# A change to a kernel

A Trainium2 kernel in raw Bass. Each change is traced through the code before it is run; then its result is given, and at the end why.

## The inputs

From the reference program:

~~~python
D_MODEL = 1024
BATCH = 1
SEQ = 256
DEPTH = 2
N_MIXERS = 2
D_FF = 2816
NORM_EPS = 1e-6
N_NORMS = 6
MACARON_WEIGHT = 0.5
GLA_HEADS = 4
GLA_DK = D_MODEL // 2
GLA_DV = D_MODEL
GLA_HK = GLA_DK // GLA_HEADS
GLA_HV = GLA_DV // GLA_HEADS
GLA_RANK = 16
GLA_GATE_NORMALIZER = 16.0
GLA_CHUNK = 64
GLA_IN = 2 * GLA_DK + 2 * GLA_DV + GLA_RANK
SSD_EXPAND = 2
SSD_DI = SSD_EXPAND * D_MODEL
SSD_HEADDIM = 64
SSD_HEADS = SSD_DI // SSD_HEADDIM
SSD_STATE = 128
SSD_GROUPS = 8
SSD_HPG = SSD_HEADS // SSD_GROUPS
SSD_CONV = 4
SSD_CHUNK = 64
SSD_CONV_DIM = SSD_DI + 2 * SSD_GROUPS * SSD_STATE
SSD_IN = SSD_DI + SSD_CONV_DIM + SSD_HEADS
kernel_name = 'hybrid_gla_ssd_macaron_sandwich'
_drawn_inputs = setup_inputs
def setup_inputs(seed: int = 0) -> dict:
    key = jax.random.key(seed)
    ks = jax.random.split(key, 20)
    f32 = jnp.float32
    n_gla = (DEPTH + 1) // 2
    n_ssd = DEPTH // 2
    def nrm(k, shape, scale):
        return jax.random.normal(k, shape, f32) * scale
    x = nrm(ks[0], (BATCH, SEQ, D_MODEL), 1.0)
    ffn_w_gate = nrm(ks[1], (DEPTH, 2, D_MODEL, D_FF), D_MODEL ** -0.5)
    ffn_w_up = nrm(ks[2], (DEPTH, 2, D_MODEL, D_FF), D_MODEL ** -0.5)
    ffn_w_down = nrm(ks[3], (DEPTH, 2, D_FF, D_MODEL), D_FF ** -0.5)
    norm_gain = 1.0 + nrm(ks[4], (DEPTH, N_NORMS, D_MODEL), 0.05)
    gla_w_in = nrm(ks[5], (n_gla, D_MODEL, GLA_IN), D_MODEL ** -0.5)
    gla_w_gk2 = nrm(ks[6], (n_gla, GLA_RANK, GLA_DK), GLA_RANK ** -0.5)
    gla_b_gk = nrm(ks[7], (n_gla, GLA_DK), 0.1)
    gla_norm = 1.0 + nrm(ks[8], (n_gla, GLA_DV), 0.05)
    gla_w_out = nrm(ks[9], (n_gla, GLA_DV, D_MODEL), GLA_DV ** -0.5)
    ssd_w_in = nrm(ks[10], (n_ssd, D_MODEL, SSD_IN), D_MODEL ** -0.5)
    ssd_conv_w = nrm(ks[11], (n_ssd, SSD_CONV, SSD_CONV_DIM), SSD_CONV ** -0.5)
    ssd_conv_b = nrm(ks[12], (n_ssd, SSD_CONV_DIM), 0.05)
    dt0 = jnp.exp(jax.random.uniform(ks[13], (n_ssd, SSD_HEADS), f32, math.log(1e-3), math.log(0.1)))
    ssd_dt_bias = dt0 + jnp.log(-jnp.expm1(-dt0))
    ssd_A_log = jnp.log(jax.random.uniform(ks[14], (n_ssd, SSD_HEADS), f32, 1.0, 16.0))
    ssd_D = 1.0 + nrm(ks[15], (n_ssd, SSD_HEADS), 0.1)
    ssd_norm = 1.0 + nrm(ks[16], (n_ssd, SSD_DI), 0.05)
    ssd_w_out = nrm(ks[17], (n_ssd, SSD_DI, D_MODEL), SSD_DI ** -0.5)
    return {'x': x, 'ffn_w_gate': ffn_w_gate, 'ffn_w_up': ffn_w_up, 'ffn_w_down': ffn_w_down,
            'norm_gain': norm_gain, 'gla_w_in': gla_w_in, 'gla_w_gk2': gla_w_gk2, 'gla_b_gk': gla_b_gk,
            'gla_norm': gla_norm, 'gla_w_out': gla_w_out, 'ssd_w_in': ssd_w_in, 'ssd_conv_w': ssd_conv_w,
            'ssd_conv_b': ssd_conv_b, 'ssd_dt_bias': ssd_dt_bias, 'ssd_A_log': ssd_A_log, 'ssd_D': ssd_D,
            'ssd_norm': ssd_norm, 'ssd_w_out': ssd_w_out}
def setup_inputs(seed=0):
    import zlib
    import numpy as np
    out = dict(_drawn_inputs(seed))
    spreads = {}
    factors = {}
    for name, (base, spread) in spreads.items():
        noise = np.random.default_rng([zlib.crc32(name.encode()), seed]).standard_normal(out[name].shape)
        drawn = base * np.exp(spread * noise) if base else spread * noise
        out[name] = __import__('jax').numpy.asarray(drawn.astype(out[name].dtype))
    for name, factor in factors.items():
        out[name] = (out[name] * factor).astype(out[name].dtype)
    return out
~~~

## The kernel

This version passes the check below. Parts that the changes do not touch are left out, as marked.

~~~python
from contextlib import ExitStack
import concourse.bass as bass
from concourse import mybir
ALU = mybir.AluOpType
ACT = mybir.ActivationFunctionType
F32 = mybir.dt.float32
F32R = mybir.dt.float32r
I32 = mybir.dt.int32
P = 128
T = 256
NT = T // P
D = 1024
KD = D // P
D_FF = 2816
UW = 256
UNIT = KD * UW
NF = D_FF // UW
EPS = 1e-6
CH = 64
HPG = 4
HD = 64
GLA_H = 4
GLA_RANK = 16
SSD_G = 8
SSD_H = 32
DI = 2048
CONV = 4
# ... lines 28 to 34 stand in the diff
NPH = len(PHASES)
def uses_in(kind, slot):
    if kind == "ffn":
        return NF if slot < 3 else 0
    return GLA_H if kind == "gla" else SSD_G
def used_before(phase, slot):
# ... lines 41 to 46 stand in the diff
    body(0, True, False, False)
    body(1, True, True, False)
# ... lines 49 to 58 left out
    def start(self, ins):
        self.k += 1
        ins.then_inc(self.sem, 1)
# ... lines 62 to 64 left out
        self.before = self.base + self.k
# ... lines 66 to 69 left out
def trunk(nc, x, ffn_w_gate, ffn_w_up, ffn_w_down, norm_gain, gla_w_in, gla_w_gk2, gla_b_gk,
          gla_norm, gla_w_out, ssd_w_in, ssd_conv_w, ssd_conv_b, ssd_dt_bias, ssd_A_log, ssd_D,
          ssd_norm, ssd_w_out, out):
    with ExitStack() as ctx:
        def sb(name, shape, dt=F32):
            return ctx.enter_context(nc.sbuf_tensor(name, shape, dt))
# ... lines 76 to 79 left out
        xres = sb("xres", [P, NT, D])
        xT = sb("xT", [P, KD, 2, T], F32R)
        hT = sb("hT", [P, 2, 2, T], F32R)
        exps = sb("exps", [P, 4096])
        scr = sb("scr", [P, 2, 2048])
        gpost = sb("gpost", [P, D])
# ... lines 86 to 106 left out
        pcol = sb("pcol", [P, 2, P])
        xtok = scr[:, 0, 0:512].rearrange("p (t n) -> p t n", t=NT)
        st = scr[:, 0, 512:1280].rearrange("p (c n) -> p c n", c=3)
        bcb = scr[:, 0, 1280:1664]
        prow = zs[:, 0, 0:2 * P].rearrange("p (a n) -> p a n", a=2)
        lrw = exps[:, 0:KD * GLA_RANK].rearrange("p (k n) -> p k n", k=KD)
        wgk = xdt[0:GLA_RANK, :, :].rearrange("p t n -> p (t n)")
        lrT = dx[0:GLA_RANK, 0, :]
        lrt = sb("lrt", [P, NT, GLA_RANK])
# ... lines 116 to 127 stand in the diff
        GG0, GS0, GB0 = 32, 40, 56
        loaded = [sem(f"loaded{s}") for s in range(4)]
        hi_done = [sem(f"hi_done{s}") for s in range(4)]
        lo_done = [sem(f"lo_done{s}") for s in range(4)]
        tile_mm = [sem(f"tile_mm{s}") for s in range(4)]
# ... lines 133 to 137 left out
        dve_step = sem("dve_step")
        sq_post, sq_pre = sem("sq_post"), sem("sq_pre")
        root_post, root_pre = sem("root_post"), sem("root_pre")
        sqrt_ready = sem("sqrt_ready")
        xg_done = sem("xg_done")
        post_read = sem("post_read")
        x_ready, xn_ready = sem("x_ready"), sem("xn_ready")
# ... lines 145 to 147 left out
        gate_sum, silu_g, h_done, h_hi, hT_ready = (sem(n) for n in (
# ... lines 149 to 153 left out
        ssd_mm, ssd_dve, ssd_act, ssd_r = sem("ssd_mm"), sem("ssd_dve"), sem("ssd_act"), sem("ssd_r")
        p1_out, p2_out, p3_out = sem("p1_out"), sem("p2_out"), sem("p3_out")
# ... lines 156 to 167 left out
        def _(sp):
# ... lines 169 to 172 left out
            def load_cols(slot, w, col, count):
                dst = raw[:, slot, :].rearrange("p (k n) -> p k n", k=KD)
                src = cols(w, at(col))
                if count is not None:
                    sp.wait_ge(lo_done[slot], count)
                for h in (1, 0):
                    ks = slice(h * KD // 2, (h + 1) * KD // 2)
                    sp.dma_start(dst[:, ks, :], src[:, ks, :]).then_inc(loaded[slot], 16)
            def load_two(slot, w, col0, col1, count):
                dst = raw[:, slot, :].rearrange("p (k c n) -> p k c n", k=KD, c=2)
                starts = at(col0), at(col1)
                sp.wait_ge(lo_done[slot], count)
                for c, col in enumerate(starts):
                    sp.dma_start(dst[:, :, c, :], cols(w, col, P)).then_inc(loaded[slot], 16)
            def load_rows(slot, w, row, count):
                dst = raw[:, slot, :].rearrange("p (j n) -> p j n", j=2)
                starts = at(row), at(row + P)
                if count is not None:
                    sp.wait_ge(lo_done[slot], count)
                for j in (1, 0):
                    sp.dma_start(dst[:, j, :], w[bass.ds(starts[j], P), :]).then_inc(loaded[slot], 16)
            for t in range(NT):
                sp.dma_start(xres[:, t, :], x[0, t * P:(t + 1) * P, :]).then_inc(x_in, 16)
# ... lines 196 to 253 left out
            for t in range(NT):
                sp.wait_ge(x_ready, NPH * NT - NT + t + 1)
                sp.dma_start(out[0, t * P:(t + 1) * P, :], xres[:, t, :]).then_inc(stored, 16)
            sp.wait_ge(stored, 16 * NT)
        @block.gpsimd
        def _(pool):
            step = Links(pool, consts)
            def norm_gain_product(b):
# ... lines 262 to 266 left out
                pool.tensor_tensor(out=NORMED[:, 0, :], in0=xres[:, 0, :], in1=gpre[:, :], op=ALU.mult).then_inc(xg_done, 1)
            pool.dma_start(gpre[:, :], gain_row(0)).then_inc(gpre_in, 16)
            step(pool.memset(ident[:, :], 0.0))
            step(pool.affine_select(out=ident[:, :], in_=ident[:, :], compare_op=ALU.not_equal, fill=1.0, base=0,
# ... lines 271 to 277 stand in the diff
            step(pool.memset(prow[:, 1, :], 0.0))
            rows = "(t c) -> t c"
            for dst, src in (
                    (prow[:, 0, :], ssd_conv_w[0].rearrange("k (t c) -> (k t) c", c=P)),
                    (prow[0:32, 1, :], ssd_conv_b[0].rearrange(rows, c=P)),
                    (prow[GG0:GG0 + 8, 1, :], gla_norm[0].rearrange(rows, c=P)),
                    (prow[GS0:GS0 + 16, 1, :], ssd_norm[0].rearrange(rows, c=P)),
                    (prow[GB0:GB0 + 4, 1, :], gla_b_gk[0].rearrange(rows, c=P)),
# ... lines 286 to 291 left out
                pool.dma_start(dst, src).then_inc(params_in, 16)
# ... lines 293 to 305 left out
            def side_products(g, proj, scan, outp):
                if not scan:
                    return
                G = groups_before("ssd")
# ... lines 310 to 325 left out
            for b in range(NPH):
# ... lines 327 to 329 left out
                if b > 0:
                    pool.dma_start(gpost[:, :], gain_row(2 * b + 1)).then_inc(gpost_in, 16)
                if b + 1 < NPH:
                    pool.dma_start(gpre[:, :], gain_row(2 * b + 2)).then_inc(gpre_in, 16)
# ... lines 334 to 343 stand in the diff
                    pool.wait_ge(ssd_dve, SSD_WEIGHTS)
                    pool.wait_ge(ssd_mm, 5)
                    pipeline(pool, SSD_G, side_products)
        @block.scalar
        def _(act):
            def hi(slot, count):
                act.wait_ge(loaded[slot], (count + 1) * 32)
                if not (isinstance(count, int) and count == 0):
                    act.wait_ge(tile_mm[slot], count * 2)
                act.activation(ws[:, slot, 0, :], raw[:, slot, :], ACT.Copy).then_inc(hi_done[slot], 1)
            def low_halves(slot, count, banks, done):
                for c in range(2):
                    act.wait_ge(tile_mm[slot], count * 2 + c + 1)
                    act.activation(lo2[:, c, :], ps[:, banks + c, T:2 * T], ACT.Copy).then_inc(done, 1)
            def tiles_out(slot, count, banks, outs, done):
                for c in range(2):
                    act.wait_ge(tile_mm[slot], count * 2 + c + 1)
                    act.activation(outs[c], ps[:, banks + c, 0:T], ACT.Copy).then_inc(done, 1)
# ... lines 362 to 379 stand in the diff
                    if b == 0:
                        act.wait_ge(x_in, 16 * NT)
# ... lines 382 to 387 stand in the diff
                        act.activation(xT[:, 4 * q:4 * q + 4, 0, t * P:(t + 1) * P],
                                       ps[:, A + 2 * t + q, :].rearrange("p (k n) -> p k n", k=4),
                                       ACT.Copy).then_inc(xT_hi, 1)
            def ffn(ph):
                f = ffns_before(ph) * NF * 2
                n0 = [used_before(ph, s) for s in range(4)]
                last = ph == NPH - 1
                def body(i, split_next):
                    low_halves(SLOT_GATE, i + n0[SLOT_GATE], A, gate_lo)
# ... lines 397 to 414 left out
            def gla_start(n0):
# ... lines 416 to 425 left out
                act.activation(et, et, ACT.Exp, scale=-1.0).then_inc(gla_act, 1)
                act.wait_ge(gla_act, 1)
                act.activation(et, et, ACT.Ln, bias=1.0).then_inc(gla_act, 1)
# ... lines 429 to 433 left out
                act.activation(exps[:, 1024:2048], dm, ACT.Exp, scale=-nrm).then_inc(gla_act, 1)
                act.activation(exps[:, 3072:4096], de, ACT.Exp, scale=nrm).then_inc(gla_act, 1)
                act.activation(exps[:, 0:1024], dm, ACT.Exp, scale=nrm).then_inc(gla_act, 1)
                act.activation(exps[:, 2048:3072], b16, ACT.Exp, scale=nrm).then_inc(gla_act, 1)
                act.activation(edl[:, 0, 0:16], b16.rearrange("p (n i) -> p n i", i=CH)[:, :, CH - 1], ACT.Exp,
                               scale=nrm).then_inc(gla_act, 1)
                hi(SLOT_P2, n0[SLOT_P2] + 1)
                tiles_out(SLOT_P3, n0[SLOT_P3], C, [vs[:, t, :] for t in range(2)], p3_out)
            def ssd_start(n0):
# ... lines 443 to 447 left out
                act.activation(dtv[:, TB, :, :], dtv[:, TB, :, :], ACT.Exp, scale=-1.0).then_inc(ssd_act, 1)
                tiles_out(SLOT_P1, n0[SLOT_P1], A, [feat[:, c, CONV - 1:] for c in range(2)], p1_out)
                hi(SLOT_P3, n0[SLOT_P3])
# ... lines 451 to 454 left out
                tiles_out(SLOT_P2, n0[SLOT_P2], A, [feat[:, 2 + c, CONV - 1:] for c in range(2)], p2_out)
                for k in range(4):
                    act.wait_ge(ssd_dve, SSD_WEIGHTS + k + 1)
                    act.activation(exps[:, k * 1024:(k + 1) * 1024], scr[:, 1, (k % 2) * 1024:(k % 2 + 1) * 1024],
# ... lines 459 to 465 stand in the diff
                    tile = c if c < 2 else 8 * c
                    act.activation(fm[:, c, :], ca[:, c, :], ACT.Silu, bias=pcol[:, 1, tile:tile + 1]).then_inc(feat_done, 1)
                tiles_out(SLOT_P3, n0[SLOT_P3], C, [zf[:, t, :] for t in range(2)], p3_out)
            def mixer(ph, kind, n):
                G = groups_before(kind)
# ... lines 471 to 473 left out
                def body(g, proj, scan, outp):
                    if not scan and not outp:
                        return
                    first = isinstance(g, int) and g == 1
                    if scan:
# ... lines 479 to 483 left out
                        act.wait_ge(p3_out if ssd else p2_out, 2 * (g - 1 + G) + 2)
# ... lines 485 to 490 left out
                    if outp:
                        act.wait_ge(yT_mm, g - 2 + G + 1)
                        for j in range(2):
                            act.activation(hT[:, j, 0, :], ps[:, C, j * T:(j + 1) * T], ACT.Copy,
                                           scale=pcol[:, 1, bass.ds(2 * g + (gain0 - 4 + j), 1)]).then_inc(yT_hi, 1)
# ... lines 496 to 509 left out
                    if scan and ssd:
                        act.wait_ge(e_mm, g - 1 + G + 1)
                        act.activation(bcb[:, :], ps[:, C, 0:384], ACT.Copy).then_inc(e_out, 1)
                    if proj:
                        hi(SLOT_P1, g + n0[SLOT_P1] + 1)
                        hi(SLOT_P2, g + n0[SLOT_P2] + 1)
                    def feature(c):
                        act.wait_ge(conv_step, 16 * g + (16 if c > 1 else 8))
                        tile = 2 * g + c if c < 2 else g + 8 * c
# ... lines 519 to 528 stand in the diff
                    if scan:
                        if ssd:
                            act.wait_ge(y_done, g)
                        for t in range(NT):
                            act.activation(JUNK[:, t * 256:(t + 1) * 256], yn[:, t, :] if ssd else ps[:, A + t, 0:256],
                                           ACT.Square, accum_out=sm[:, 8 + t:9 + t]).then_inc(y_sq, 1)
                    if proj:
                        tiles_out(SLOT_P3, g + n0[SLOT_P3], C, [(zf if ssd else vs)[:, t, :] for t in range(2)], p3_out)
# ... lines 537 to 543 stand in the diff
                    ffn(ph)
                elif kind == "gla":
# ... lines 546 to 552 left out
        def _(dve):
            step = Links(dve, dve_step)
            def lo(slot, count):
                dve.wait_ge(hi_done[slot], count + 1)
                dve.tensor_tensor(ws[:, slot, 1, :], raw[:, slot, :], ws[:, slot, 0, :].bitcast(F32),
                                  ALU.subtract).then_inc(lo_done[slot], 1)
            def sums(low, count, banks, outs, done):
                for c in range(2):
                    dve.wait_ge(low, count + c + 1)
                    dve.tensor_tensor(outs[c], ps[:, banks + c, 0:T], lo2[:, c, :], ALU.add).then_inc(done, 1)
            def rsqrt2(ss, width):
                m, y, a, mh = (sm[:, o:o + 2] for o in (16, 18, 20, 22))
                step(dve.tensor_scalar(m, ss, 1.0 / width, EPS, ALU.mult, ALU.add))
                step.start(dve.tensor_scalar(mh, m, -0.5, None, ALU.mult))
                step(dve.tensor_scalar(y.bitcast(I32), m.bitcast(I32), 1, None, ALU.logical_shift_right))
                step(dve.tensor_scalar(y.bitcast(I32), y.bitcast(I32), -1.0, MAGIC, ALU.mult, ALU.add))
                for _ in range(3):
                    for o, wait in ((0, step.start), (1, step)):
                        c = slice(o, o + 1)
                        wait(dve.scalar_tensor_tensor(out=a[:, c], in0=y[:, c], scalar=mh[:, c], in1=y[:, c],
# ... lines 573 to 584 stand in the diff
                step(dve.scalar_tensor_tensor(out=y, in0=a, scalar=1.5, in1=y, op0=ALU.add, op1=ALU.mult))
# ... lines 586 to 599 stand in the diff
                if b == 0:
                    dve.wait_ge(x_in, 16 * NT)
# ... lines 602 to 604 left out
                step(dve.tensor_tensor(NORMED[:, 1, :], xres[:, 1, :], gpre[:, :], ALU.mult))
                for t in range(NT):
                    r = inverse_root(2 + t, sq_pre, root_pre, NT * b + t + 1)
# ... lines 608 to 617 left out
            def ffn(ph):
                f = ffns_before(ph) * NF * 2
                n0 = [used_before(ph, s) for s in range(4)]
                last = ph == NPH - 1
                def body(i, split_next):
# ... lines 623 to 631 left out
                    for c in range(2):
                        dve.wait_ge(h_hi, i * 2 + f + c + 1)
                        dve.tensor_tensor(hT[:, c, 1, :], fm[:, 2 + c, :], hT[:, c, 0, :].bitcast(F32),
                                          ALU.subtract).then_inc(hT_ready, 1)
# ... lines 636 to 641 left out
            def gla_start(n0):
# ... lines 643 to 650 left out
                dve.tensor_tensor(lrt[:, :, :], lrt[:, :, :], ps[:, C:E + 1, 0:GLA_RANK], ALU.add).then_inc(gla_dve, 1)
# ... lines 652 to 664 left out
                dve.tensor_tensor_scan(out=z, data0=reset, data1=g16, initial=0.0, op0=ALU.mult,
                                       op1=ALU.add).then_inc(gla_dve, 1)
# ... lines 667 to 677 left out
            def decayed(g, count, which):
                dve.wait_ge(p1_out, count + 2)
                for o in which:
                    dve.scalar_tensor_tensor(out=fm[:, o, :], in0=ca[:, o % 2, :], scalar=1.0 if o % 2 else P ** -0.5,
                                             in1=exps[:, bass.ds(g * T + o * 1024, T)],
                                             op0=ALU.mult, op1=ALU.mult).then_inc(feat_done, 1)
            def convolution(g, c0):
                for k in range(CONV):
                    for j in range(2):
                        c = c0 + j
                        tile = 2 * g + c if c < 2 else g + 8 * c
                        src, tap = feat[:, c, k:k + T], pcol[:, 0, bass.ds(tile + 32 * k, 1)]
                        if k == 0:
                            ins = dve.tensor_scalar(ca[:, c, :], src, tap, None, ALU.mult)
                        else:
                            dve.wait_ge(conv_step, 16 * g + (4 * c0 + 2 * k + j - 1))
                            ins = dve.scalar_tensor_tensor(out=ca[:, c, :], in0=src, scalar=tap, in1=ca[:, c, :],
                                                           op0=ALU.mult, op1=ALU.add)
                        ins.then_inc(conv_step, 1)
            def ssd_start(n0):
# ... lines 698 to 722 left out
                dve.wait_ge(ssd_mm, 1)
# ... lines 724 to 726 left out
                G = groups_before("ssd")
# ... lines 728 to 731 left out
                for k in range(4):
                    t, h = k // 2, k % 2
                    seg = scr[:, 1, h * 1024:(h + 1) * 1024].rearrange("p (h i) -> p h i", i=CH)
                    bank = A if h else C
                    dve.wait_ge(ssd_mm, 2 + k)
                    if t:
                        dve.wait_ge(ssd_act, 6 + h)
                    step(dve.tensor_tensor(seg, ps[:, bank:bank + 2, :].rearrange("p b (h i) -> p (b h) i", i=CH),
# ... lines 740 to 751 stand in the diff
                ssd = kind == "ssd"
                gain0 = GS0 if ssd else GG0
                def by_head(ap):
                    return ap.rearrange("p (h d) -> p h d", h=HPG)
                def heads(ap, rows=P):
                    return ap.rearrange("p (h d) -> p h d", d=1).broadcast_to([rows, HPG, HD])
                def body(g, proj, scan, outp):
                    if not scan and not outp:
                        return
                    first = isinstance(g, int) and g == 1
                    c0 = g * 2 + 2 * G
                    if outp:
                        for j in range(2):
                            dve.wait_ge(yT_hi, 2 * (g - 2 + G) + 2)
                            dve.scalar_tensor_tensor(out=hT[:, j, 1, :], in0=ps[:, C, j * T:(j + 1) * T],
                                                     scalar=pcol[:, 1, bass.ds(2 * g + (gain0 - 4 + j), 1)],
# ... lines 768 to 778 stand in the diff
                            dve.wait_ge(e_out, g)
                            cb = bcb[:, 256:384].rearrange("p (t i) -> p t i", t=2)
                            step(dve.tensor_tensor(cb, cb, mk, ALU.mult))
                            for t in range(NT):
                                dve.tensor_tensor(
                                    wm[:, t, :, :],
                                    exps[:, bass.ds(g * HPG * CH + (t * 2048 - HPG * CH), HPG * CH)].rearrange("p (h i) -> p h i", h=HPG),
                                    cb[:, t, :].rearrange("p (h i) -> p h i", h=1).broadcast_to([P, HPG, CH]),
                                    ALU.mult).then_inc(w_done, 1)
                        else:
                            dve.wait_ge(e_mm, g - 1 + G + 1)
                            dve.tensor_tensor(wm[:, :, 0, :], ps[:, C, 0:P].rearrange("p (t i) -> p t i", t=2), mk,
# ... lines 791 to 801 stand in the diff
                            dve.wait_ge(upd_mm, 2 * (g - 1 + G) + (1 if c == 0 else 2))
                            new = ps[:, bank[c][0], bank[c][1]:bank[c][1] + 256]
# ... lines 804 to 807 left out
                            if ssd:
                                step(dve.tensor_tensor(by_head(st[:, c, :]), by_head(st[:, c - 1, :]),
                                                       heads(edl[:, c, bass.ds((g - 1) * HPG, HPG)]), ALU.mult))
                                dve.tensor_tensor(st[:, c, :], st[:, c, :], new, ALU.add).then_inc(state_done, 1)
                            else:
                                dve.scalar_tensor_tensor(out=st[:, c, :], in0=st[:, c - 1, :],
# ... lines 814 to 820 stand in the diff
                        if ssd:
                            dve.wait_ge(tok_mul, 4 * g)
# ... lines 823 to 825 left out
                            step(dve.tensor_tensor(y_all, ps[:, A, :], dx[:, :, :].rearrange("p t n -> p (t n)"), ALU.add))
                            dve.wait_ge(off_mm, g - 1 + G + 1)
                            for t in range(NT):
                                r = slice(CH, P) if t == 0 else slice(0, P)
                                dve.tensor_tensor(by_head(vs[r, t, :]), by_head(ps[r, B, t * 256:(t + 1) * 256]),
                                                  heads(dtv[r, CDEC, t, hs], r.stop - r.start), ALU.mult).then_inc(y_out, 1)
                            for t in range(NT):
                                r = slice(CH, P) if t == 0 else slice(0, P)
                                dve.wait_ge(y_out, 2 * (g - 1 + G) + t + 1)
                                step.start(dve.tensor_tensor(yn[r, t, :], yn[r, t, :], vs[r, t, :], ALU.add))
# ... lines 836 to 838 left out
                        else:
                            dve.wait_ge(zs_done, g - 1 + G + 1)
                            for t in range(NT):
                                dve.wait_ge(y_sq, 2 * (g - 1 + G) + t + 1)
# ... lines 843 to 849 stand in the diff
                            dve.wait_ge(y_done, g)
                        else:
# ... lines 852 to 857 stand in the diff
                with dve.Fori(2, n) as g:
                    step.body(g, 2, per)
# ... lines 860 to 864 left out
            lo(SLOT_GATE, 0)
            lo(SLOT_UP, 0)
            dve.wait_ge(consts, CONST_ALL)
# ... lines 868 to 880 left out
        def _(pe):
            def features(slot, banks):
                for c in range(2):
                    bank = ps[:, banks + c, :]
                    for k in range(KD):
# ... lines 886 to 888 left out
                        mm = pe.matmul(bank[:, 0:T], ws[:, slot, 1, off:off + P], xT[:, k, 0, :],
                                       start=False, stop=(k == KD - 1), skip_group_check=True)
                    mm.then_inc(tile_mm[slot], 1)
            def feature_tiles(slot, banks):
                for c in range(2):
                    for k in range(KD):
                        off = k * UW + c * P
                        for a, b in ((0, 0), (0, 1), (1, 0)):
                            mm = pe.matmul(ps[:, banks + c, 0:T], ws[:, slot, a, off:off + P], xT[:, k, b, :],
                                           start=(k == 0 and a + b == 0), stop=(k == KD - 1 and a == 1),
                                           skip_group_check=True)
                    mm.then_inc(tile_mm[slot], 1)
            def token_tiles(slot, banks):
                for t in range(NT):
                    for k in range(KD):
                        for a, b in ((0, 0), (0, 1), (1, 0)):
                            mm = pe.matmul(ps[:, banks + t, 0:UW], xT[:, k, a, t * P:(t + 1) * P],
# ... lines 906 to 908 left out
                    mm.then_inc(tile_mm[slot], 1)
            def open_banks(ph):
                if ph == 0:
                    pe.wait_ge(consts, CONST_EPS)
                else:
                    pe.wait_ge(post_read, NT * ph)
                for b in range(4):
# ... lines 916 to 931 stand in the diff
                open_banks(b)
                for t in range(NT):
                    pe.wait_ge(xn_ready, NT * b + t + 1)
                    for q in range(2):
                        for k in range(4):
                            col = (4 * q + k) * P
                            mm = pe.transpose(ps[:, A + 2 * t + q, k * P:(k + 1) * P], NORMED[:, t, col:col + P], ident[:, :])
                        mm.then_inc(xnT, 1)
            def ffn(ph):
# ... lines 941 to 943 left out
                def body(i, first):
# ... lines 945 to 948 left out
                    if not first:
                        split(SLOT_DOWN, i + n0[SLOT_DOWN] - 1)
                        pe.wait_ge(hT_ready, i * 2 + f)
                        output(SLOT_DOWN, False)
                    split(SLOT_UP, i + n0[SLOT_UP])
                    if not first:
                        pe.wait_ge(up_sum, i * 2 + f)
                    features(SLOT_UP, C)
                body(0, True)
# ... lines 958 to 965 stand in the diff
                    for k in range(KD):
                        pe.matmul(bank.rearrange("p (a n) -> p a n", a=2), xT[:, k, 0, t * P:(t + 1) * P],
                                  sw[:, k, :, 0:width], start=(k == 0), stop=False, skip_group_check=True)
                        mm = pe.matmul(bank[:, 0:width], xT[:, k, 1, t * P:(t + 1) * P], sw[:, k, 0, 0:width],
                                       start=False, stop=(k == KD - 1), skip_group_check=True)
                    mm.then_inc(small_mm, 1)
            def gla_start(n0):
                pe.wait_ge(params_in, 16 * 11)
                for a in range(2):
                    mm = pe.transpose(ps[:, B, a * P:(a + 1) * P], prow[:, a, :], ident[:, :])
                mm.then_inc(cols_T, 1)
# ... lines 977 to 982 left out
                for t in range(NT):
                    mm = pe.transpose(ps[0:GLA_RANK, C, t * P:(t + 1) * P], lrt[:, t, :], ident[:, :])
                mm.then_inc(gla_mm, 1)
                pe.wait_ge(gla_dve, 2)
                for h in range(GLA_H):
                    mm = pe.matmul(ps[:, C + h // 2, (h % 2) * T:(h % 2 + 1) * T], wgk[:, h * P:(h + 1) * P], lrT,
                                   start=True, stop=True, skip_group_check=True)
                mm.then_inc(gla_mm, 1)
# ... lines 991 to 996 left out
            def ssd_start(n0):
                G = groups_before("ssd")
# ... lines 999 to 1002 left out
                pe.wait_ge(consts, CONST_ALL)
                pe.wait_ge(ssd_dve, 2)
                for t in range(NT):
# ... lines 1006 to 1008 left out
                    for c in range(2):
                        o = 128 + (2 * t + c) * 32
                        mm = pe.matmul(ps[:, C, o:o + 32], half[:, c, :], rhs, start=True, stop=True, skip_group_check=True)
                mm.then_inc(ssd_mm, 1)
# ... lines 1013 to 1016 left out
                for k in range(4):
# ... lines 1018 to 1020 left out
                    if k == 1:
                        pe.wait_ge(p2_out, 2 * G + 2)
                    if t:
# ... lines 1024 to 1030 stand in the diff
                pe.wait_ge(ssd_dve, SSD_WEIGHTS + 3)
                token_tiles(SLOT_P3, C)
                pe.wait_ge(ssd_dve, SSD_WEIGHTS + 4)
            def mixer(ph, kind, n):
                G = groups_before(kind)
                n0 = [used_before(ph, s) for s in range(4)]
                ssd = kind == "ssd"
                def body(g, proj, scan, outp):
                    if not scan and not outp:
                        return
                    first = isinstance(g, int) and g == 1
                    last = not proj and not scan
                    c0 = g * 2 + 2 * G
                    if proj:
                        split(SLOT_P1, g + n0[SLOT_P1])
                        if scan and not first:
                            pe.wait_ge(y_out, c0 - 2)
                        if scan:
                            pe.wait_ge(p2_out, c0)
                        feature_tiles(SLOT_P1, A)
                    if outp:
                        pe.wait_ge(yn_done, 2 * (g - 2 + G) + 2)
                        if scan:
                            pe.wait_ge(p3_out, c0)
                        for j in range(2):
                            for t in range(NT):
                                mm = pe.transpose(ps[:, C, j * T + t * P:j * T + (t + 1) * P],
                                                  yn[:, t, j * P:(j + 1) * P], ident[:, :])
                        mm.then_inc(yT_mm, 1)
                    if scan:
                        pe.wait_ge(feat_done, 4 * (g - 1 + G) + 4)
                        pe.wait_ge(p3_out, 2 * (g - 1 + G) + 2)
                        for t in range(NT):
                            if ssd:
                                for j in range(2):
                                    o = (2 * t + j) * P
                                    mm = pe.transpose(ps[:, E, o:o + P], fm[:, j, t * P:(t + 1) * P], ident[:, :])
                            else:
                                mm = pe.transpose(ps[:, E, t * P:(t + 1) * P], fm[:, 3, t * P:(t + 1) * P], ident[:, :])
                        mm.then_inc(tok_T, 1)
                    if proj:
                        split(SLOT_P2, g + n0[SLOT_P2])
                        pe.wait_ge(p1_out, c0 + 2)
# ... lines 1074 to 1077 left out
                    if scan:
# ... lines 1079 to 1089 left out
                        mm.then_inc(e_mm, 1)
# ... lines 1091 to 1094 left out
                    if scan:
# ... lines 1096 to 1101 left out
                        if proj:
                            pe.wait_ge(p2_out, c0 + 2)
                        for c, (bank, o) in ((0, (E, 0)), (2, (E, 256)), (1, (C, 0))):
# ... lines 1105 to 1108 left out
                            if c:
                                mm.then_inc(upd_mm, 1)
                        if ssd:
# ... lines 1112 to 1117 left out
                            mm.then_inc(in_mm, 1)
# ... lines 1119 to 1129 left out
                        mm.then_inc(off_mm, 1)
# ... lines 1131 to 1168 left out
~~~

## The check

Each version is built for the chip and then run in the instruction-level simulator with its race detector on. The run must end, and the outputs must be finite and agree with the reference within bounds. A version can fail by a data race, a semaphore race, a deadlock, NaN or inf, wrong values, a read of memory that it has not written, or a refusal by the build. The simulator fills memory that was never written with NaN and refuses most reads of bytes that still belong to an earlier tile.

## Change 1, to the kernel above

~~~diff
--- before.py
+++ after.py
@@ -28,7 +28,7 @@
 MAGIC = float(0x5F3759DF)
 SLOT_P1, SLOT_P2, SLOT_P3, SLOT_O = 0, 1, 2, 3
 SLOT_GATE, SLOT_UP, SLOT_DOWN = 0, 1, 2
-CONST_IDENT, CONST_EPS, CONST_ALL = 2, 4, 17
+CONST_IDENT, CONST_EPS, CONST_ALL = 2, 5, 18
 SSD_WEIGHTS = 4
 SSD_STEPS, GLA_STEPS = 19, 13
 PHASES = [("ffn", 0, 0), ("gla", 0, 0), ("ffn", 0, 1), ("ffn", 1, 0), ("ssd", 0, 0), ("ffn", 1, 1)]
@@ -41,6 +41,8 @@
     return sum(uses_in(PHASES[q][0], slot) for q in range(phase))
 def groups_before(kind):
     return 0 if kind == "gla" else GLA_H
+def weight_of(phase):
+    return 0.5 if PHASES[phase][0] == "ffn" else 1.0
 def ffns_before(phase):
     return sum(PHASES[q][0] == "ffn" for q in range(phase))
 def pipeline(eng, n, body):
@@ -116,12 +118,14 @@
         hb = sb("hb", [P, 3, SSD_H])
         dtv = sb("dtv", [P, 8, NT, SSD_H])
         edl = sb("edl", [P, 4, SSD_H])
-        sm = sb("sm", [P, 32])
+        sm = sb("sm", [P, 44])
         ps = ctx.enter_context(nc.psum_tensor("ps", [P, 8, 512], F32))
         JUNK = scr[:, 1, 0:D]
         NORMED = scr[:, 0, :].rearrange("p (t d) -> p t d", t=NT)
-        EPS_COL, DUMMY = sm[:, 30:31], sm[:, 29:30]
-        T1 = scr[:, 1, D:2 * D]
+        EPS_COL = {1.0: sm[:, 30:31], 0.5: sm[:, 31:32]}
+        DUMMY = sm[:, 29:30]
+        GAINED = scr[:, 1, D:2 * D], scr[:, 0, D:2 * D]
+        R_ROWS = scr[:, 0, :], exps[:, 2048:4096]
         DT, DA, CS, CSL, WST, CDEC, TA, TB = range(8)
         A, B, C, E = 4, 5, 6, 7
         CW0, CB0 = 0, 0
@@ -271,7 +275,8 @@
                                     pattern=[[-1, P]], channel_multiplier=1))
             assert step.k == CONST_IDENT
             step(pool.memset(zr[:, :].bitcast(F32), 0.0))
-            step(pool.memset(EPS_COL, EPS))
+            for weight, col in EPS_COL.items():
+                step(pool.memset(col, EPS / weight ** 2))
             assert step.k == CONST_EPS
             norm_gain_product(0)
             pool.dma_start(gpost[:, :], gain_row(1)).then_inc(gpost_in, 16)
@@ -334,10 +339,8 @@
                 if PHASES[b][0] == "ssd":
                     pool.wait_ge(ssd_dve, 2)
                     for t in range(NT):
-                        if t:
-                            pool.wait_ge(ssd_mm, 3)
                         pool.tensor_tensor(
-                            out=scr[:, 0, :].rearrange("p (h i) -> p h i", i=CH),
+                            out=R_ROWS[t].rearrange("p (h i) -> p h i", i=CH),
                             in0=dtv[:, DA, t, :].rearrange("p (h i) -> p h i", i=1).broadcast_to([P, SSD_H, CH]),
                             in1=mask[:, :].rearrange("p (h i) -> p h i", h=1).broadcast_to([P, SSD_H, CH]),
                             op=ALU.mult).then_inc(ssd_r, 1)
@@ -362,18 +365,18 @@
             def norm(b):
                 if b > 0:
                     act.wait_ge(sqrt_ready, b)
-                act.activation(DUMMY, EPS_COL, ACT.Sqrt).then_inc(sqrt_ready, 1)
-                def mean_root(src, col, squares, roots, count):
+                act.activation(DUMMY, EPS_COL[1.0], ACT.Sqrt).then_inc(sqrt_ready, 1)
+                def mean_root(src, col, squares, roots, count, weight=1.0):
                     act.activation(JUNK, src, ACT.Square, accum_out=sm[:, col:col + 1]).then_inc(squares, 1)
                     act.wait_ge(squares, count)
-                    act.activation(sm[:, col + 4:col + 5], sm[:, col:col + 1], ACT.Sqrt, scale=1.0 / D,
-                                   bias=EPS_COL).then_inc(roots, 1)
+                    act.activation(sm[:, col + 4:col + 5], sm[:, col:col + 1], ACT.Sqrt,
+                                   scale=1.0 / (D * weight ** 2), bias=EPS_COL[weight]).then_inc(roots, 1)
                 if b > 0:
                     slot = SLOT_DOWN if PHASES[b - 1][0] == "ffn" else SLOT_O
                     for t in range(NT):
                         act.wait_ge(tile_mm[slot], 2 * used_before(b, slot) - 1 + t)
                         mean_root(ps[:, 2 * t:2 * t + 2, :].rearrange("p b n -> p (b n)"), t, sq_post, root_post,
-                                  NT * (b - 1) + t + 1)
+                                  NT * (b - 1) + t + 1, weight_of(b - 1))
                 if b == NPH:
                     return
                 for t in range(NT):
@@ -382,6 +385,8 @@
                     else:
                         act.wait_ge(x_ready, NT * (b - 1) + t + 1)
                     mean_root(xres[:, t, :], 2 + t, sq_pre, root_pre, NT * b + t + 1)
+                if b == 0:
+                    hi(SLOT_GATE, 0)
                 for t in range(NT):
                     for q in range(2):
                         act.wait_ge(xnT, 2 * NT * b + 2 * t + q + 1)
@@ -459,7 +464,7 @@
                                    ACT.Exp).then_inc(ssd_act, 1)
                     if k == 0:
                         hi(SLOT_P1, n0[SLOT_P1] + 1)
-                    if k == 1:
+                    if k == 3:
                         hi(SLOT_P2, n0[SLOT_P2] + 1)
                 for c in range(4):
                     act.wait_ge(conv_step, 16 if c > 1 else 8)
@@ -519,10 +524,13 @@
                         act.activation(fm[:, c, :], ca[:, c, :], ACT.Silu,
                                        bias=pcol[:, 1, bass.ds(tile, 1)]).then_inc(feat_done, 1)
                     if proj and ssd:
-                        for c in range(3):
+                        for c in range(2):
                             feature(c)
                     if scan:
                         hi(SLOT_O, g - 1 + n0[SLOT_O])
+                    if proj and ssd:
+                        feature(2)
+                    if scan:
                         act.wait_ge(off_mm, g - 1 + G + 1)
                     if proj and ssd:
                         feature(3)
@@ -537,7 +545,6 @@
                 pipeline(act, n, body)
             act.wait_ge(consts, CONST_EPS)
             norm(0)
-            hi(SLOT_GATE, 0)
             hi(SLOT_UP, 0)
             for ph, (kind, layer, which) in enumerate(PHASES):
                 if kind == "ffn":
@@ -573,12 +580,11 @@
                                                       op0=ALU.mult, op1=ALU.mult))
                     step(dve.scalar_tensor_tensor(out=y, in0=a, scalar=1.5, in1=y, op0=ALU.add, op1=ALU.mult))
                 return y
-            def inverse_root(col, squares, roots, count):
+            def inverse_root(col, squares, roots, count, weight=1.0):
                 ss, root = sm[:, col:col + 1], sm[:, col + 4:col + 5]
-                first = 13 if col == 3 else 10
-                mh, y, a = (sm[:, o:o + 1] for o in range(first, first + 3))
+                mh, y, a = (sm[:, o:o + 1] for o in range(32 + 3 * col, 35 + 3 * col))
                 dve.wait_ge(squares, count)
-                step.start(dve.tensor_scalar(mh, ss, -0.5 / D, -0.5 * EPS, ALU.mult, ALU.add))
+                step.start(dve.tensor_scalar(mh, ss, -0.5 / (D * weight ** 2), -0.5 * EPS / weight ** 2, ALU.mult, ALU.add))
                 dve.wait_ge(roots, count)
                 step(dve.reciprocal(y, root))
                 step(dve.scalar_tensor_tensor(out=a, in0=y, scalar=mh, in1=y, op0=ALU.mult, op1=ALU.mult))
@@ -586,14 +592,15 @@
                 return y
             def norm(b):
                 if b > 0:
-                    weight = 0.5 if PHASES[b - 1][0] == "ffn" else 1.0
                     dve.wait_ge(gpost_in, 16 * b)
                     for t in range(NT):
-                        r = inverse_root(t, sq_post, root_post, NT * (b - 1) + t + 1)
-                        dve.scalar_tensor_tensor(out=T1, in0=ps[:, 2 * t:2 * t + 2, :].rearrange("p b n -> p (b n)"),
-                                                 scalar=r, in1=gpost[:, :], op0=ALU.mult, op1=ALU.mult).then_inc(post_read, 1)
-                        dve.wait_ge(post_read, NT * (b - 1) + t + 1)
-                        dve.scalar_tensor_tensor(out=xres[:, t, :], in0=T1, scalar=weight, in1=xres[:, t, :],
+                        count = NT * (b - 1) + t + 1
+                        dve.wait_ge(sq_post, count)
+                        dve.tensor_tensor(GAINED[t], ps[:, 2 * t:2 * t + 2, :].rearrange("p b n -> p (b n)"), gpost[:, :],
+                                          ALU.mult).then_inc(post_read, 1)
+                        r = inverse_root(t, sq_post, root_post, count, weight_of(b - 1))
+                        dve.wait_ge(post_read, count)
+                        dve.scalar_tensor_tensor(out=xres[:, t, :], in0=GAINED[t], scalar=r, in1=xres[:, t, :],
                                                  op0=ALU.mult, op1=ALU.add).then_inc(x_ready, 1)
                 if b == NPH:
                     return
@@ -740,12 +747,10 @@
                                            dtv[:, CS, t, h * 16:(h + 1) * 16].rearrange("p (h i) -> p h i", i=1).broadcast_to([P, 16, CH]),
                                            ALU.subtract))
                     dve.tensor_scalar(seg, seg, 0.0, None, ALU.min).then_inc(ssd_dve, 1)
-                    if k == 0:
-                        lo(SLOT_P1, n0[SLOT_P1] + 1)
-                    if k == 1:
-                        lo(SLOT_P2, n0[SLOT_P2] + 1)
+                lo(SLOT_P1, n0[SLOT_P1] + 1)
                 dve.wait_ge(p2_out, 2 * G + 2)
                 convolution(0, 2)
+                lo(SLOT_P2, n0[SLOT_P2] + 1)
             def mixer(ph, kind, n):
                 G = groups_before(kind)
                 n0 = [used_before(ph, s) for s in range(4)]
@@ -768,11 +773,11 @@
                                                      in1=hT[:, j, 0, :].bitcast(F32), op0=ALU.mult,
                                                      op1=ALU.subtract).then_inc(yT_lo, 1)
                     if proj:
-                        lo(SLOT_P3, g + n0[SLOT_P3])
                         if ssd:
                             dve.wait_ge(p1_out, c0 + 2)
                             dve.wait_ge(feat_done, 4 * (g + G))
                             convolution(g, 0)
+                        lo(SLOT_P3, g + n0[SLOT_P3])
                     if scan:
                         mk = mask[:, :].rearrange("p (t i) -> p t i", t=1).broadcast_to([P, NT, CH])
                         if ssd:
@@ -791,11 +796,6 @@
                                               ALU.mult).then_inc(w_done, 2)
                     if proj:
                         lo(SLOT_P1, g + n0[SLOT_P1] + 1)
-                        if ssd:
-                            dve.wait_ge(p2_out, c0 + 2)
-                            convolution(g, 2)
-                        else:
-                            decayed(g, c0, (1, 3, 0))
                     if scan:
                         bank = [(E, 0), (C, 0), (E, 256)]
                         for c in range(3):
@@ -814,7 +814,11 @@
                                                          scalar=edl[:, 0, bass.ds(4 * g + (c - 4), 1)], in1=new,
                                                          op0=ALU.mult, op1=ALU.add).then_inc(state_done, 1)
                     if proj:
-                        lo(SLOT_P2, g + n0[SLOT_P2] + 1)
+                        if ssd:
+                            dve.wait_ge(p2_out, c0 + 2)
+                            convolution(g, 2)
+                        else:
+                            decayed(g, c0, (1, 3, 0))
                     if scan:
                         if not first:
                             dve.wait_ge(yT_mm, g - 1 + G)
@@ -843,7 +847,9 @@
                                 dve.tensor_tensor(yn[:, t, :], ps[:, A + t, 0:256], zs[:, t, :], ALU.mult).then_inc(y_out, 1)
                             if proj:
                                 decayed(g, c0, (2,))
-                        lo(SLOT_O, g - 1 + n0[SLOT_O])
+                    if proj:
+                        lo(SLOT_P2, g + n0[SLOT_P2] + 1)
+                    if scan:
                         dve.wait_ge(y_sq, 2 * (g - 1 + G) + 2)
                         y = rsqrt2(sm[:, 8:10], 256)
                         if ssd:
@@ -852,6 +858,7 @@
                             dve.wait_ge(y_out, 2 * (g - 1 + G) + 2)
                         for t in range(NT):
                             dve.tensor_scalar(yn[:, t, :], yn[:, t, :], y[:, t:t + 1], None, ALU.mult).then_inc(yn_done, 1)
+                        lo(SLOT_O, g - 1 + n0[SLOT_O])
                 body(0, True, False, False)
                 body(1, True, True, False)
                 per = SSD_STEPS if ssd else GLA_STEPS
@@ -916,16 +923,17 @@
                     for q in range(4):
                         pe.matmul(ps[:, b, q * P:(q + 1) * P], zr[:, :], zr[:, :], start=(q == 0), stop=False,
                                   skip_group_check=True)
-            def output(slot, last):
+            def output(slot, last, rows=(0, 1)):
                 for t in range(NT):
                     for n in range(2):
-                        for j in range(2):
+                        for j in rows:
                             for a, b in ((0, 0), (0, 1), (1, 0)):
                                 off = j * D + n * 512
                                 mm = pe.matmul(ps[:, 2 * t + n, :], hT[:, j, a, t * P:(t + 1) * P],
                                                ws[:, slot, b, off:off + 512], start=False,
                                                stop=(last and j == 1 and a == 1), skip_group_check=True)
-                    mm.then_inc(tile_mm[slot], 1)
+                    if 1 in rows:
+                        mm.then_inc(tile_mm[slot], 1)
             def split(slot, count):
                 pe.wait_ge(lo_done[slot], count + 1)
             def norm(b):
@@ -958,8 +966,9 @@
                 with pe.Fori(1, NF) as i:
                     body(i, False)
                 split(SLOT_DOWN, NF - 1 + n0[SLOT_DOWN])
-                pe.wait_ge(hT_ready, NF * 2 + f)
-                output(SLOT_DOWN, True)
+                for j in range(2):
+                    pe.wait_ge(hT_ready, NF * 2 - 1 + j + f)
+                    output(SLOT_DOWN, True, (j,))
             def small(width):
                 for t in range(NT):
                     bank = ps[:, C + t, 0:2 * width]
@@ -1024,7 +1033,7 @@
                         pe.wait_ge(ssd_dve, SSD_WEIGHTS + h + 1)
                     for b in range(2):
                         mm = pe.matmul(ps[:, (A if h else C) + b, :], blk[:, :],
-                                       scr[:, 0, (2 * h + b) * 512:(2 * h + b + 1) * 512], start=True, stop=True,
+                                       R_ROWS[t][:, (2 * h + b) * 512:(2 * h + b + 1) * 512], start=True, stop=True,
                                        skip_group_check=True)
                     mm.then_inc(ssd_mm, 1)
                 split(SLOT_P3, n0[SLOT_P3])
~~~

### Trace

1. The diff, hunk by hunk.
- `CONST_EPS` becomes 5 and `CONST_ALL` 18; `weight_of` is added.
- `sm` grows to 44 columns. `EPS_COL` becomes two columns (30, 31). `T1` becomes `GAINED` (`scr[:,1,D:2D]`, `scr[:,0,D:2D]`). `R_ROWS` is `scr[:,0,:]` and `exps[:,2048:4096]`.
- Pool: two EPS memsets; the wait on `ssd_mm` 3 before the second R product goes.
- ACT: the weight is folded into the post root; `hi(SLOT_GATE, 0)` moves into `norm(0)`; `hi(SLOT_P2)` moves from k==1 to k==3; `feature(2)` moves behind `hi(SLOT_O)`.
- DVE: `inverse_root` scratch moves to 32+3*col; the gain product runs before the root; the `lo` calls, `convolution` and `decayed` are reordered.
- PE: the last FFN `output` is split by row; the R matmuls read `R_ROWS[t]`.

2. Constants. Two memsets replace one, each through `step`, so `step.k` goes from 3 to 5 at `assert step.k == CONST_EPS`. The later total rises by one, to 18. ACT runs `act.wait_ge(consts, CONST_EPS)` before `norm(0)`, so both EPS columns are written before any bias read.

3. `sm` columns. For col 0 to 3 the scratch is 32..34, 35..37, 38..40 and 41..43, inside 44. Printed users are 0..9, 16..23, 29 and 30; column 31 has no other printed user. The growth is 48 bytes per partition.

4. Weight algebra. With w = 0.5, the root is sqrt(ss*4/D + 4*eps) = sqrt(mean+eps)/0.5, so its reciprocal is 0.5/sqrt(mean+eps). `mh` is -0.5 times the same scaled quantity, so the Newton step refines that value. The old `scalar=weight` is replaced by `scalar=r`. `weight_of(b - 1)` is used on both engines, and the pre-norm keeps 1.0. Values agree.

5. PSUM in the post norm. Does DVE now read a bank that ACT or PE uses? For t=0 DVE waits `sq_post`, which fires when ACT's Square over banks 0,1 completes. ACT then works on `sm`, and its next Square reads banks 2,3. PE finishes tile t=0 before `tile_mm` and writes only 2,3 after that. For t=1 DVE reads banks 2,3 after the second `sq_post`, while ACT goes on to `xres`. PE reopens banks only after `post_read` reaches `NT * ph`. The Trainium skill's PSUM page forbids two engines on one bank and quadrant at once; no such pair remains.

6. `GAINED[1]` shares bytes with `NORMED[:,1,:]`, with `st` columns 1024..1279 and with `bcb`.
- The PE transposes of the old `NORMED` precede that phase's final `tile_mm`, which leads through ACT to `sq_post`. PE reads of `st` and `bcb` also precede the last output matmuls, since the skill says matmuls complete in program order.
- ACT's `bcb` write precedes its Square.
- DVE's later `NORMED[:,1,:]` write follows the `xres[:,1,:]` update that reads `GAINED[1]`. Lines 602 to 604 are left out, but that product reads `xres[:,1,:]`, so whatever orders that read after the second `x_ready` orders this overwrite too.
- `GAINED` to `xres` within DVE is covered by `dve.wait_ge(post_read, count)`, and `r` by `step`. The skill says the DVE's automatic per-op DRAIN alone is not enough, and these waits exist.

7. R rows. Pool writes `exps[:,2048:4096]` after `ssd_dve` 2, with no wait for PE. Who else touches those bytes?
- The printed earlier readers belong to the GLA phase, two FFN phases back.
- ACT writes `exps` at `k*1024`. k=0 and 1 cover 0..2047. k=2 writes 2048..3071 after `ssd_dve` SSD_WEIGHTS+3, which DVE reaches after `ssd_mm` 4. That is PE's k=2 matmul pair (t=1, h=0), reading exactly `R_ROWS[1][:,0:1024]`. k=3 writes 3072..4095 after `ssd_mm` 5, the h=1 pair. Every read ends before its overwrite.
- `R_ROWS[0]` is no longer overwritten for t=1, so the dropped `ssd_mm` 3 wait guarded only that reuse. Pool still waits for `ssd_mm` 5 before `side_products`. The PE wait on `ssd_r` lies in lines left out. Both operands stay F32.

8. `hi(SLOT_GATE, 0)` in `norm(0)`. It waits for 32 on `loaded[0]` and skips `tile_mm`, since count is the integer 0. DVE's `lo` consumes `hi_done` later. Could ACT block PE? Only on the first load; the lines that issue it are left out, but nothing printed makes a first load depend on ACT.

9. `ssd_start`. DVE no longer does `lo` inside the k loop. `lo(SLOT_P1, ..)` needs ACT's hi at k==0, which follows `ssd_dve` SSD_WEIGHTS+1. `convolution(0, 2)` needs `p2_out`, issued by ACT before its k loop. `lo(SLOT_P2, ..)` needs the hi at k==3, which follows SSD_WEIGHTS+4, already incremented by DVE. ACT's features wait for `conv_step` 8 and 16, both reached before that `lo`. No cycle.

10. Mixer body, trip g=2, SSD. DVE runs `convolution(2, 0)`, lo P3(2), the score product, lo P1(3), states, `convolution(2, 2)`, the y sums, lo P2(3), the root and yn, then lo O(1). The relative order of the `lo` calls is the old one: P3, P1, P2, O. An in-order load stream on SP therefore sees the same order.
- Does `convolution(2, 0)` before lo P3(2) close a cycle? It waits for `p1_out`, produced from PE's P1 tile, which precedes the P2 tile that PE runs under `split(SLOT_P2, ..)`. `feat_done` 4*(g+G) belongs to earlier groups. No printed step toward `p1_out` needs lo P3(2).
- Could `feature(2)` behind `hi(SLOT_O, 1)` deadlock? That hi waits for group 0's output, whose row-low half was made in body 1. `feature(2)` feeds only the next body. `convolution(g, 2)` waits for `p2_out` after states that wait for `upd_mm`, and PE's updates already wait for `p2_out`. No cycle.
- `ca` tiles 2,3 are free, because `feat_done` was awaited before `convolution(g, 0)`. `feat` is not refilled before ACT's `feature(3)` has seen `conv_step` 16g+16.
- `lo(SLOT_O, g-1)` at the end is needed by the output of group g-1 in the next body; the y_sq wait before it does not depend on it.

11. GLA trips. `decayed(g, c0, (1, 3, 0))` moves later, behind states. Its old guard `e_mm` still precedes it, and `fm` tile 2 is still written last. `feat_done` increments stay on DVE in the same order. For the last body with scan, proj is false, so `lo(SLOT_P2)` is skipped as before. The number of `step` calls per body is unchanged, so 19 and 13 still hold.

12. Split output. `hT_ready` gets one increment for c=0, then one for c=1. j=0 waits for NF*2-1+f = 21+f and j=1 for 22+f: exactly the rows each pass reads. `tile_mm` is incremented only in the row-1 pass, twice as before, and its t=0 increment follows all matmuls on banks 0,1. `stop` falls on j=1, a=1. Every matmul has `start=False` on opened banks.

13. Weighing. No fault was found. The riskiest new access is Pool's write and PE's read of `exps[:,2048:4096]`, closed by DVE's `dve.wait_ge(ssd_mm, 2 + k)` before ACT's Exp writes. Next is `GAINED[1]` over `NORMED` and `st`, closed by `dve.wait_ge(sq_post, count)`. The remaining risk sits in left-out waits. The forecast is a pass.

Verdict before the run: it passes the check (chance of passing: 85 in 100).

### Result

The version passed the check.

## Why change 1 passed

A near version failed with a data race:

~~~text
RaceCondition: Single-core race (core 0)
WRITE(sm) without proper synchronization with prior op READ(sm) which is DVE instruction #144, but this WRITE is only synchronized with DVE instructions through #143.
Prior Instruction I-1499 : DVE TensorScalarPtr wait:S[post_read]>=1 out=[dt.float32@xres_set:[[2048, 128], [1, 1024]]] in=[dt.float32@scr_set+3072:[[4096, 128], [1, 1024]], dt.float32@sm_set+11:[[32, 128], [1, 1]], dt.float32@xres_set:[[2048, 128], [1, 1024]]] op0=AluOpType.mult reverse0=False op1=AluOpType.add reverse1=False apply_transpose=False is_tensor_scalar_addr=False is_scalar_tensor_tensor=True is_tensor_tensor_scan=False negate_second_output=False  update:S[x_ready]++1
[cut]
~~~

From that version to this one:

~~~diff
--- before.py
+++ after.py
@@ -119,5 +119,5 @@
         dtv = sb("dtv", [P, 8, NT, SSD_H])
         edl = sb("edl", [P, 4, SSD_H])
-        sm = sb("sm", [P, 32])
+        sm = sb("sm", [P, 44])
         ps = ctx.enter_context(nc.psum_tensor("ps", [P, 8, 512], F32))
         JUNK = scr[:, 1, 0:D]
@@ -583,6 +583,5 @@
             def inverse_root(col, squares, roots, count, weight=1.0):
                 ss, root = sm[:, col:col + 1], sm[:, col + 4:col + 5]
-                first = 13 if col == 3 else 10
-                mh, y, a = (sm[:, o:o + 1] for o in range(first, first + 3))
+                mh, y, a = (sm[:, o:o + 1] for o in range(32 + 3 * col, 35 + 3 * col))
                 dve.wait_ge(squares, count)
                 step.start(dve.tensor_scalar(mh, ss, -0.5 / (D * weight ** 2), -0.5 * EPS / weight ** 2, ALU.mult, ALU.add))
~~~

The easiest place to break was the scalar `r` in the post norm. Before the change, `r` was read by the product that incremented `post_read`, and `dve.wait_ge(post_read, NT * (b - 1) + t + 1)` followed. That read was therefore complete before t=1 reused the scratch. Now `r` is read by the last operation, the `xres[:, t, :]` update that increments `x_ready`. DVE waits for nothing from it before t=1's `inverse_root`; ACT's post root does not wait for it either.

What keeps it right is `range(32 + 3 * col, 35 + 3 * col)`: t=0 has y in column 33, t=1 in column 36.

The near version kept `first = 13 if col == 3 else 10`, so both tiles had y in column 11. Its message names I-1499, which waits `post_read`>=1 and reads `sm_set+11` and `scr_set+3072`. That is t=0's update with `GAINED[0]`. The write is not named; likely it is t=1's `reciprocal(y, root)`, synchronized only through #143 while the read is #144. The deciding rule, that a DVE overwrite needs synchronization covering the earlier DVE read, comes from the message.

The trace in hindsight. The forecast was right, but the trace missed the closest risk. Step 3 counted the new scratch ranges, 32..34 to 41..43, only for space and against other printed users of `sm`. Step 6 covered the write of `r` before its read "by `step`", and did not ask whether t=1 overwrites it while t=0's update still reads it. Step 13 therefore ranked `exps` and `GAINED[1]` as riskiest and left this reuse out. Steps 6, 7 and 8 rested partly on left-out lines: what stands before the gain product, the PE wait on `ssd_r` and the first load. The pass settles those doubts for the checker only; nothing about the chip was run.

To carry over. When a change moves the read of a scratch scalar from an operation that is waited on to one that is not, check that the next trip's write of that column comes behind a wait or an explicit drain that covers that read, or goes to another column, on the same engine too.
